# A change to a kernel

A Trainium2 kernel in raw Bass. Each change is traced through the code before it is run; then its result is given, and at the end why.

## The inputs

From the reference program:

~~~python
D_MODEL = 1024
BATCH = 1
SEQ = 512
DEPTH = 2
DEC_BATCH = 8
DEC_SEQ = 4
PAST_LEN = 4096
PAGE_SIZE = 128
HEAD_DIM = 64
N_HEADS = D_MODEL // HEAD_DIM
N_KV_HEADS_A = 4
WINDOW_A = 128
DILATED_GROUPS = ((128, 1), (512, 4), (2048, 16))
N_GROUPS_B = len(DILATED_GROUPS)
BLOCK = 128
NUM_BUCKETS = 32
MAX_DISTANCE = 2048
D_FF = ((8 * D_MODEL // 3 + 127) // 128) * 128
ALPHA = (2 * DEPTH) ** 0.25
BETA = (8 * DEPTH) ** -0.25
LN_EPS = 1e-5
NEG_INF = -1e30
N_LAYERS_A = (DEPTH + 1) // 2
N_LAYERS_B = DEPTH // 2
QKV_A = (N_HEADS + 2 * N_KV_HEADS_A) * HEAD_DIM
QKV_B = N_GROUPS_B * 3 * N_HEADS * HEAD_DIM
SCALE = HEAD_DIM ** -0.5
kernel_name = "hybrid_swa_sink_dilated_macaron_deepnorm_step"
_drawn_inputs = setup_inputs
def setup_inputs(seed: int = 0) -> dict:
    key = jax.random.key(seed)
    ks = jax.random.split(key, 20)
    f32 = jnp.float32
    nrm = lambda k, shape, scale: jax.random.normal(k, shape, f32) * scale
    lb_a = min(WINDOW_A, PAST_LEN)
    lb_b = [min(w, PAST_LEN) for (w, _) in DILATED_GROUPS]
    return {
        "x_prompt": nrm(ks[0], (BATCH, SEQ, D_MODEL), 1.0),
        "x_sample": nrm(ks[1], (DEC_BATCH, DEC_SEQ, D_MODEL), 1.0),
        "cache_a_kv": nrm(ks[2], (N_LAYERS_A, DEC_BATCH, lb_a, 2, N_KV_HEADS_A, HEAD_DIM), 1.0),
        "cache_b1_kv": nrm(ks[3], (N_LAYERS_B, DEC_BATCH, lb_b[0], 2, N_HEADS, HEAD_DIM), 1.0),
        "cache_b2_kv": nrm(ks[4], (N_LAYERS_B, DEC_BATCH, lb_b[1], 2, N_HEADS, HEAD_DIM), 1.0),
        "cache_b3_kv": nrm(ks[5], (N_LAYERS_B, DEC_BATCH, lb_b[2], 2, N_HEADS, HEAD_DIM), 1.0),
        "rel_bias_table": nrm(ks[6], (NUM_BUCKETS, N_HEADS), 0.3),
        "ln_gain": 1.0 + nrm(ks[7], (DEPTH, 3, D_MODEL), 0.02),
        "ln_bias": nrm(ks[8], (DEPTH, 3, D_MODEL), 0.02),
        "ffn_w_gate": nrm(ks[9], (DEPTH, 2, D_MODEL, D_FF), D_MODEL ** -0.5),
        "ffn_w_up": nrm(ks[10], (DEPTH, 2, D_MODEL, D_FF), D_MODEL ** -0.5),
        "ffn_w_down": nrm(ks[11], (DEPTH, 2, D_FF, D_MODEL), BETA * D_FF ** -0.5),
        "attn_a_w_qkv": nrm(ks[12], (N_LAYERS_A, D_MODEL, QKV_A), D_MODEL ** -0.5),
        "attn_a_w_o": nrm(ks[13], (N_LAYERS_A, N_HEADS * HEAD_DIM, D_MODEL), BETA * (N_HEADS * HEAD_DIM) ** -0.5),
        "attn_a_sinks": nrm(ks[14], (N_LAYERS_A, N_HEADS), 0.5),
        "attn_b_w_qkv": nrm(ks[15], (N_LAYERS_B, D_MODEL, QKV_B), D_MODEL ** -0.5),
        "attn_b_w_o": nrm(ks[16], (N_LAYERS_B, N_HEADS * HEAD_DIM, D_MODEL), BETA * (N_HEADS * HEAD_DIM) ** -0.5),
    }
def setup_inputs(seed=0):
    import zlib
    import numpy as np
    out = dict(_drawn_inputs(seed))
    spreads = {}
    factors = {'rel_bias_table': 2.83, 'attn_a_sinks': 8.0}
    for name, (base, spread) in spreads.items():
        noise = np.random.default_rng([zlib.crc32(name.encode()), seed]).standard_normal(out[name].shape)
        drawn = base * np.exp(spread * noise) if base else spread * noise
        out[name] = __import__('jax').numpy.asarray(drawn.astype(out[name].dtype))
    for name, factor in factors.items():
        out[name] = (out[name] * factor).astype(out[name].dtype)
    return out
~~~

## The kernel

This version passes the check below. Parts that the changes do not touch are left out, as marked.

~~~python
from contextlib import ExitStack
import numpy as np
import concourse.bass as bass
from concourse import mybir
F32 = mybir.dt.float32
F32R = mybir.dt.float32r
ALU = mybir.AluOpType
ACT = mybir.ActivationFunctionType
AX_X = mybir.AxisListType.X
P = 128
D_MODEL = 1024
KC = D_MODEL // P
# ... lines 13 to 16 left out
TOK = SEQ + SAMPLE
HALF = TOK // 2
D_FF = ((8 * D_MODEL // 3 + 127) // 128) * 128
FC = D_FF // P
FU = FC // 2
# ... lines 22 to 82 left out
def build(nc, t, o):
# ... lines 84 to 86 left out
    with ExitStack() as ctx:
# ... lines 88 to 103 left out
        xh = sb("xh", [P, KC, TOK], F32R)
        xl = sb("xl", [P, KC, TOK], F32R)
        raw = [sb(f"raw{i}", [P, FU, P]) for i in range(RAW)]
        wh = [sb(f"wh{i}", [P, FU, P], F32R) for i in range(2)]
        wl = [sb(f"wl{i}", [P, FU, P], F32R) for i in range(2)]
        ident = sb("ident", [P, P])
# ... lines 110 to 189 left out
        bank = [ctx.enter_context(nc.psum_tensor(f"bank{i}", [P, 512], F32)) for i in range(8)]
        raw_in = [sem(f"raw_in{i}") for i in range(RAW)]
        wh_rdy, wl_rdy = sem("wh_rdy"), sem("wl_rdy")
        mm_done = sem("mm_done")
# ... lines 194 to 199 left out
        ln_msq, ln_dev, ln_rs, ln_nrm, ln_xh = (sem("ln_" + n) for n in ("msq", "dev", "rs", "nrm", "xh"))
# ... lines 201 to 259 left out
        def acc(s, h):
            return bank[2 * s + h][:, 0:HALF]
        halves = [slice(0, HALF), slice(HALF, TOK)]
# ... lines 263 to 291 left out
        def skewed(eng, n_pairs, stages):
            last = max(lag for _, lag in stages)
# ... lines 294 to 312 left out
        count = {"kt": [0, 0], "ss": [0, 0], "cp": 0, "v": 0}
        for r in runs:
            r.kt_before, r.ss_before, r.cp_after, r.cp0 = [], [], [], count["cp"]
            for i, (gi, g, kind, p_) in enumerate(r.items):
                b = i % 2
                r.kt_before.append(count["kt"][b])
                r.ss_before.append(count["ss"][b])
                count["ss"][b] += 16
                if kind == "k":
                    count["kt"][b] += 16
                if kind == "v":
                    count["v"] += 16
                else:
                    count["cp"] += 1
                r.cp_after.append(count["cp"])
            r.kt_total, r.ss_total, r.v_total, r.cp_total = list(count["kt"]), list(count["ss"]), count["v"], count["cp"]
# ... lines 329 to 429 left out
        def _(sp):
            sp.dma_start(ident[:], t["c_ident"]).then_inc(cst_ld, 16)
# ... lines 432 to 570 left out
            def load_decode(layer):
                L = LAYER[layer]
                D = L["D"]
                sp.wait_ge(d_zero, 2 * layer + 1)
                for k in range(2):
                    sp.dma_start(D["qn"][k * SAMPLE:(k + 1) * SAMPLE], q_d[layer]).then_inc(d_qn, 16)
                def load_cached(x, which):
                    n, g, taus = x.what
                    slot_free(x)
                    sp.dma_start(D["kv"][x.slot][:], cached(layer, n, g, taus[0], which)).then_inc(d_kv[x.slot], 16)
                for p_ in range(L["end"]):
                    if keys_at(L, p_):
                        load_cached(keys_at(L, p_), 0)
                    for x in L["kn"][2 * p_:2 * p_ + 2]:
                        load_new(layer, x, 0)
                    if values_at(L, p_):
                        load_cached(values_at(L, p_), 1)
                    for i, x in enumerate(L["vn"]):
                        if p_ == new_value_at(L, i):
                            load_new(layer, x, 1)
            peeled = 0
            for ph in phases:
                if ph is qkv[0]:
                    load_qkv_a(ph, range(RAW))
                    load_bias(pass_a)
                    load_qkv_a(ph, range(RAW, ph.units))
                elif ph.kind == "qkv":
                    if not peeled:
                        load_first(ph)
                    load_bias(pass_b[2 * ph.run.rnd + (ph.run.items[0][1] > 0)])
                    n0 = 4 * ph.run.rnd + 2 * (ph.run.items[0][1] > 0)
                    keep_small(1, n0, n0 + 2)
                    keep_small(0, n0, n0 + 2)
                    load_units(ph, 1)
                else:
                    if ph is down[0, 0]:
                        load_norms()
                        repeat_lines()
                    if ph.kind == "down" and ph.l == 0:
                        load_decode_constants(ph.f)
                    load_units(ph, peeled)
                peeled = int(ph.kind == "qkv")
                if peeled:
                    load_first(ph.next)
                if ph is qkv[0]:
                    load_decode(0)
                if ph is qkv[1, 1, 1]:
                    load_decode(1)
            for b in range(NBLK + 1):
                sp.wait_ge(out_ca, b + 1)
                sp.wait_ge(out_cv, b + 1)
                if b < NBLK:
                    sp.dma_start(o["y_prompt"][0, b * P:(b + 1) * P, :], yout[:, b, :]).then_inc(out_done, 16)
                else:
                    sp.dma_start(o["y_sample"].rearrange("n t d -> (n t) d"), yout[0:SAMPLE, NBLK, :]).then_inc(out_done, 16)
            for f in range(2 * DEPTH):
                sp.wait_ge(copy_done[f], 16 * RAW * (UP_ITS + DOWN_ITS))
            sp.wait_ge(copy_done[2 * DEPTH], 16 * 2 * 4)
            sp.wait_ge(new_done, 16 * 4)
            sp.wait_ge(v_out, count["v"])
            for b in range(2):
                sp.wait_ge(kt_out[b], count["kt"][b])
                sp.wait_ge(ss_out[b], count["ss"][b])
            sp.wait_ge(out_done, 16 * (NBLK + 1))
        @block.tensor
        def _(pe):
            def gemm(slot, ks, hi, lo, s, hs, start, stop):
                for k in ks:
                    for h in hs:
                        a = acc(s, h)
                        pe.matmul(a, wl[slot][:, k, :], hi(k)[:, halves[h]], start=start and k == 0, stop=False)
                        pe.matmul(a, wh[slot][:, k, :], lo(k)[:, halves[h]], start=False, stop=False)
                        last = pe.matmul(a, wh[slot][:, k, :], hi(k)[:, halves[h]], start=False, stop=stop and k == ks[-1])
                return last
            def x_hi_(k):
                return xh[:, k, :]
            def x_lo_(k):
                return xl[:, k, :]
            def unit(ph, it, j):
                pe.wait_ge(wl_rdy, it * RAW + (ph.u0 + j + 5))
# ... lines 651 to 666 stand in the diff
            def centre(n):
                for h in range(2):
                    pe.wait_ge(z_add[h], KC * n + 1)
                    mm = pe.matmul(bank[4 + h][:, 0:HALF], ones_c[:], z[:, 0, halves[h]], start=True, stop=True)
                mm.then_inc(c_mm, 1)
            def stats(n, m, hs=(0, 1)):
                for h in hs:
                    if m:
                        pe.wait_ge(z_add[h], KC * n + m + 1)
                    else:
                        pe.wait_ge(z0_rdy, n + 1)
                    pe.matmul(bank[4 + h][:, 0:HALF], ones[:], z[:, m, halves[h]], start=m == 0, stop=m == KC - 1)
                for h in hs:
                    pe.wait_ge(sq_rdy, sq_count(n, m, h))
                    mm = pe.matmul(bank[6 + h][:, 0:HALF], ones[:], sqb[m % 2][:, halves[h]], start=m == 0, stop=m == KC - 1)
                mm.then_inc(st_read, 1)
            def acc_ready(ph, n, m):
                if m < 2:
                    pe.wait_ge(acc_free[m], ph.t0 // 2 + 2)
                else:
                    pe.wait_ge(z_add[1], KC * n + m - 1)
            def project_down(ph, n):
                def part(i, hs, ks=range(FU)):
                    m, u = i // 2, i % 2
                    return gemm(u, ks, lambda k: hh[:, u * FU + k, :], lambda k: hl[:, u * FU + k, :], m % 2, hs, u == 0, u == 1)
                def weights_ready(i):
                    pe.wait_ge(wl_rdy, ph.u0 + i + 5)
                    pe.wait_ge(hl_rdy, FC * ph.ffn + (FC if i % 2 else FU) + 2)
                for i in range(14):
                    weights_ready(i)
                    if i % 2 == 0:
                        acc_ready(ph, n, i // 2)
                    part(i, (0, 1)).then_inc(mm_done, 1)
                    if i == 2:
                        centre(n)
                    if i == 5:
                        stats(n, 0)
                    if i >= 5 and i % 2:
                        stats(n, (i - 3) // 2)
                weights_ready(14)
                acc_ready(ph, n, 7)
                part(14, (0,))
                weights_ready(15)
                part(15, (0,)).then_inc(half_done, 1)
                stats(n, 6)
                part(14, (1,), range(5))
# ... lines 713 to 718 stand in the diff
                    return gemm(i % 2, ks, x_hi_, x_lo_, i % 2, hs, True, ks[-1] == KC - 1)
                for i in range(6):
                    pe.wait_ge(wl_rdy, ph.u0 + i + 5)
                    acc_ready(ph, n, i)
                    if i == 1:
                        part(i, (0, 1), range(4))
                        centre(n)
                        part(i, (0, 1), range(4, KC)).then_inc(mm_done, 1)
                    else:
                        part(i, (0, 1)).then_inc(mm_done, 1)
                    if i >= 4:
                        stats(n, 2 * i - 8)
                        stats(n, 2 * i - 7)
                for i in (6, 7):
                    pe.wait_ge(wl_rdy, ph.u0 + i + 5)
                    acc_ready(ph, n, i)
                    mm = part(i, (0,))
                mm.then_inc(half_done, 1)
                stats(n, 4)
                stats(n, 5)
                part(6, (1,)).then_inc(mm_done, 1)
                stats(n, 6, (0,))
# ... lines 741 to 746 stand in the diff
                    pe.transpose(bank[4 + b][:, c * P:(c + 1) * P], R["st"][b][:, c * P:(c + 1) * P], ident[:])
                pe.transpose(bank[6 + b][0:SAMPLE, 0:P], R["st"][b][:, SEQ:TOK], ident[:]).then_inc(tr_done, 1)
            def qkv_run(ph, n):
                r = ph.run
                def turn(it, j):
                    pe.wait_ge(acc_free[(j - 1) % 2], it * 2 + ((ph.t0 + j - 1) // 2 + 3))
                    pe.wait_ge(tr_free[(j - 1) % 2], it * 2 + ((r.tr0 + j - 1) // 2 + 2))
                    tokens_major(r.R, (j - 1) % 2)
                if ph.paired:
                    first_units(ph, n)
                for j in range(RAW):
                    if j > 1 or not ph.paired:
                        unit(ph, 0, j)
                    if j:
                        turn(0, j)
                with pe.Fori(1, ph.units // RAW) as it:
                    for j in range(RAW):
                        unit(ph, it, j)
                        turn(it, j)
                turn(ph.units // RAW, 0)
            def attention(ps, run):
                R = ps.R
                all_read(run.ph)
                pe.wait_ge(qk_cp, run.cp_total)
                for b in range(2):
                    pe.wait_ge(tr_free[b], (run.tr0 + run.n) // 2 + 2)
                def scores(i, blk):
                    b = blk % 2
                    pe.wait_ge(qs_rdy, i * 4 + (ps.u0 + blk + 1))
                    pe.wait_ge(sm_done, i * 4 + (ps.u0 + blk + 1))
                    for hd in range(2):
                        if ps.dilated:
                            for g in range(2):
                                rhs = R["k"][g][:, bass.ds(i, 1), blk * P:(blk + 1) * P].rearrange("p o n -> p (o n)")
                                c = hd * 256 + g * P
                                mm = pe.matmul(bank[b][:, c:c + P], R["qs"][b][:, 2 * g + hd, :], rhs, start=True, stop=True)
                        else:
                            c0 = first_col(ps, blk)
                            kt_ = i // 4 if ps is pass_a else i
                            rhs = R["k"][0][:, bass.ds(kt_, 1), (blk - 1) * P + c0:(blk + 1) * P].rearrange("p o n -> p (o n)")
                            mm = pe.matmul(bank[b][:, hd * 256 + c0:(hd + 1) * 256], R["qs"][b][:, hd, :], rhs, start=True, stop=True)
                    mm.then_inc(sc_done, 1)
                def turn(i, blk):
                    b = blk % 2
                    pe.wait_ge(ex_done, i * 4 + (ps.u0 + blk + 1))
                    pe.wait_ge(ptc_done, i * 4 + (ps.u0 + blk + 1))
                    for hd in range(2):
                        for kb in range(first_col(ps, blk) // P, 2):
                            c = hd * 256 + kb * P
                            mm = pe.transpose(bank[4 + b][:, c:c + P], R["st"][b][:, c:c + P], ident[:])
                    mm.then_inc(pt_done, 1)
                def values(i, blk):
                    b = blk % 2
                    pe.wait_ge(ptc_done, i * 4 + (ps.u0 + blk + 3))
                    pe.wait_ge(oev_done, i * 4 + (ps.u0 + blk + 1))
                    vt = i // 4 if ps is pass_a else i
                    for hd in range(2):
                        kbs = range(first_col(ps, blk) // P, 2)
                        for kb in kbs:
                            if ps.dilated:
                                src = R["v"][kb][:, blk, bass.ds(vt * P, P)]
                            else:
                                src = R["v"][0][:, blk - 1 + kb, bass.ds(vt * P, P)]
                            c = hd * 256 + kb * P
                            mm = pe.matmul(bank[2 + b][:, hd * P:(hd + 1) * P], R["kt"][b][:, c:c + P], src,
                                           start=kb == kbs[0], stop=kb == kbs[-1])
                    mm.then_inc(pv_done, 1)
                skewed(pe, ps.pairs, [(scores, 0), (turn, 1), (values, 2)])
                end = ps.u0 + ps.units
                pe.wait_ge(sm_done, end + 2)
                pe.wait_ge(ptc_done, end + 2)
                pe.wait_ge(oev_done, end + 2)
            def outputs_a():
                for b in range(NBLK):
                    pe.wait_ge(ow_rdy, b + 1)
                for p_ in range(PAIRS):
                    if p_ >= 2:
                        pe.wait_ge(ot_v, p_ - 1)
                    for b in range(NBLK):
                        mm = pe.transpose(bank[6 + p_ % 2][:, b * P:(b + 1) * P], RA["o"][0][:, b, p_ * P:(p_ + 1) * P], ident[:])
                    mm.then_inc(ot_done, 1)
            def outputs_b(r):
                pe.wait_ge(ow_rdy, NBLK + 8 * (r + 1))
                for p_ in range(4):
                    if p_:
                        pe.wait_ge(ot_v, PAIRS + 4 * r + p_)
                    for y in range(2):
                        for b in range(NBLK):
                            mm = pe.transpose(bank[6 + y][:, b * P:(b + 1) * P], RB["o"][y][:, b, p_ * P:(p_ + 1) * P], ident[:])
                    mm.then_inc(ot_done, 1)
            def decode(layer):
# ... lines 838 to 854 left out
                def scores_by_row(T):
# ... lines 856 to 859 left out
                    for g in range(G):
                        mm = pe.transpose(bank[4][:, g * P:(g + 1) * P], D["s"][:, g, T * P:(T + 1) * P], ident[:])
                    mm.then_inc(d_st, 1)
                def probs_by_key(T):
# ... lines 864 to 867 left out
                    for g in range(G):
                        mm = pe.transpose(bank[5][:, g * P:(g + 1) * P], D["sm"][T % 2][:, g * P:(g + 1) * P], ident[:])
# ... lines 870 to 895 left out
                for p_ in range(PAIRS):
                    src = D["qn"][0:SAMPLE, 0, :] if layer == 0 else D["ot"][0:SAMPLE, :]
                    mm = pe.transpose(bank[4][:, p_ * SAMPLE:(p_ + 1) * SAMPLE], src[:, p_ * P:(p_ + 1) * P], ident[0:SAMPLE, 0:SAMPLE])
# ... lines 899 to 907 left out
            for c in range(KC):
                if c >= 4:
                    pe.wait_ge(ln_aff, c - 3)
                for b in range(NBLK):
                    pe.transpose(bank[c % 4][:, b * P:(b + 1) * P], xin[:, b, c * P:(c + 1) * P], ident[:])
                pe.transpose(bank[4 + c % 4][:, 0:SAMPLE], xsin[:, c * P:(c + 1) * P], ident[0:SAMPLE, 0:SAMPLE]).then_inc(init_t, 1)
# ... lines 914 to 945 left out
            for b in range(NBLK + 1):
# ... lines 947 to 951 left out
                for c in range(KC):
                    mm = pe.transpose(bank[2 * (b % 2) + c // 4][0:w, (c % 4) * P:(c % 4 + 1) * P], z[:, c, b * P:b * P + w], ident[:])
# ... lines 954 to 970 left out
        def stage_tile(eng, copy, r, i):
# ... lines 972 to 980 left out
            else:
                u0, u1 = HALF // 4, (SEQ - HALF) // 4
                v = st[:, 0:SEQ].rearrange("p (c u) -> p c u", c=4)
                copy(v[:, :, 0:u0], acc(s, 0).rearrange("p (u c) -> p c u", c=4))
                copy(v[:, :, u0:u0 + u1], acc(s, 1)[:, 0:SEQ - HALF].rearrange("p (u c) -> p c u", c=4))
                copy(st[:, SEQ:TOK], acc(s, 1)[:, SEQ - HALF:HALF]).then_inc(acc_free[s], 1)
# ... lines 987 to 1003 left out
        def _(act):
            def split(ph, i, j, it):
                act.wait_ge(raw_in[j], it * (16 * ph.dmas) + (ph.land0[j] + 16 * ph.dmas))
                act.wait_ge(mm_done, i + (ph.u0 + 1))
                act.copy(wh[j % 2][:, 0:ph.chunks, :], raw[j][:, 0:ph.chunks, :]).then_inc(wh_rdy, 1)
# ... lines 1009 to 1015 left out
            def centre(n):
                act.wait_ge(c_mm, n + 1)
                act.copy(rstd[:, halves[0]], bank[4][:, 0:HALF])
                act.copy(rstd[:, halves[1]], bank[5][:, 0:HALF]).then_inc(c_rdy, 1)
# ... lines 1020 to 1030 left out
            def mean_square(n, h):
                act.wait_ge(st_read, sq_count(n, KC - 1, h))
                act.activation(sqb[0][:, halves[h]], bank[4 + h][:, 0:HALF], ACT.Square).then_inc(ln_msq, 1)
# ... lines 1034 to 1036 left out
            def affine(n, h, q, last):
                act.wait_ge(ln_nrm, 8 * n + 4 * h + q + 1)
                for c in (2 * q, 2 * q + 1):
                    v = z[:, c, halves[h]]
                    if not last:
                        act.activation(xh[:, c, halves[h]], v, ACT.Identity, bias=shift[:, n, c:c + 1], scale=gain[:, n, c:c + 1])
# ... lines 1043 to 1083 left out
            def high(k, c):
                act.wait_ge(ln_aff, KC * k + c + 1)
                act.copy(xh[:, c, :], z[:, c, :]).then_inc(x_hi, 1)
# ... lines 1087 to 1123 left out
            def outputs_a():
                for p_ in range(PAIRS):
                    act.wait_ge(ot_done, p_ + 1)
                    act.copy(xh[:, p_, 0:SEQ], bank[6 + p_ % 2][:]).then_inc(ot_a, 1)
            def keep_high(r):
                act.wait_ge(ot_v, PAIRS + 4 * (r + 1))
                act.copy(xh[:, 4 * r:4 * r + 4, 0:SEQ], RB["at"][:]).then_inc(sp_h, 1)
# ... lines 1131 to 1141 left out
            def decode(layer):
# ... lines 1143 to 1186 left out
                act.copy(xh[:, :, SEQ:TOK], bank[4][:, 0:KC * SAMPLE].rearrange("p (c s) -> p c s", c=KC)).then_inc(d_ta, 1)
# ... lines 1188 to 1235 left out
        def _(dve):
            steps = {"cmb": 0}
            def split(ph, i, j, it):
                dve.wait_ge(wh_rdy, i + (ph.u0 + 1))
                v = wh[j % 2][:, 0:ph.chunks, :]
# ... lines 1241 to 1263 left out
            def spread(n, h):
                dve.wait_ge(ln_msq, 2 * n + h + 1)
                r = rstd[:, halves[h]]
                dve.scalar_tensor_tensor(r, bank[6 + h][:, 0:HALF], LN_EPS, sqb[0][:, halves[h]], ALU.add, ALU.subtract).then_inc(ln_rs, 1)
                dve.wait_ge(ln_rs, 2 * (2 * n + h) + 1)
                dve.reciprocal(r, r).then_inc(ln_rs, 1)
            def deviate(n, h, q):
                m = bank[4 + h][:, None, 0:HALF].to_broadcast([P, 2, HALF])
                dve.tensor_tensor(pair(h, q), pair(h, q), m, ALU.subtract).then_inc(ln_dev, 1)
            def scale(n, h, q):
# ... lines 1274 to 1276 left out
                r = rstd[:, None, halves[h]].to_broadcast([P, 2, HALF])
                dve.tensor_tensor(pair(h, q), pair(h, q), r, ALU.mult).then_inc(ln_nrm, 1)
            def low(n, h, q):
                dve.wait_ge(ln_xh, 8 * n + 4 * h + q + 1)
                c = slice(2 * q, 2 * q + 2)
                dve.tensor_tensor(xl[:, c, halves[h]], pair(h, q), xh[:, c, halves[h]].bitcast(F32), ALU.subtract).then_inc(x_lo[h], 2)
# ... lines 1283 to 1330 left out
            def low_first(c):
                dve.wait_ge(x_hi, c + 1)
                for h in range(2):
                    dve.tensor_tensor(xl[:, c, halves[h]], z[:, c, halves[h]], xh[:, c, halves[h]].bitcast(F32), ALU.subtract).then_inc(x_lo[h], 1)
# ... lines 1335 to 1394 left out
            def outputs_a():
                for p_ in range(PAIRS):
                    dve.wait_ge(ot_a, p_ + 1)
                    dve.tensor_tensor(xl[:, p_, 0:SEQ], bank[6 + p_ % 2][:], xh[:, p_, 0:SEQ].bitcast(F32), ALU.subtract).then_inc(ot_v, 1)
            def keep_low(r):
                dve.wait_ge(sp_h, r + 1)
                dve.tensor_tensor(xl[:, 4 * r:4 * r + 4, 0:SEQ], RB["at"][:], xh[:, 4 * r:4 * r + 4, 0:SEQ].bitcast(F32), ALU.subtract).then_inc(sp_l, 1)
# ... lines 1402 to 1413 left out
            def decode(layer):
# ... lines 1415 to 1544 left out
                dve.tensor_tensor(xl[:, :, SEQ:TOK], v, xh[:, :, SEQ:TOK].bitcast(F32), ALU.subtract).then_inc(d_tv, 1)
# ... lines 1546 to 1594 left out
        def _(pool):
# ... lines 1596 to 1761 left out
def kernel(**inputs):
# ... lines 1763 to 1776 left out
    return tuple(r.results[0][f"out_{name}"] for name, _ in _OUTS)
~~~

## The check

Each version is built for the chip and then run in the instruction-level simulator with its race detector on. The run must end, and the outputs must be finite and agree with the reference within bounds. A version can fail by a data race, a semaphore race, a deadlock, NaN or inf, wrong values, a read of memory that it has not written, or a refusal by the build. The simulator fills memory that was never written with NaN and refuses most reads of bytes that still belong to an earlier tile.

## Change 1, to the kernel above

~~~diff
--- before.py
+++ after.py
@@ -651,16 +651,23 @@
                 pe.wait_ge(acc_free[j % 2], it * 2 + (ph.t0 // 2 + j // 2 + 2))
                 gemm(j % 2, range(KC), x_hi_, x_lo_, j % 2, (0, 1), True, True).then_inc(mm_done, 1)
             def first_units(ph, n):
+                if n:
+                    keep_busy(0, 12)
                 for j in range(2):
                     pe.wait_ge(wl_rdy, ph.u0 + j + 5)
                     pe.wait_ge(acc_free[j], ph.t0 // 2 + 2)
                 for h in range(2):
+                    if h and n:
+                        keep_busy(6, 20)
                     for k in range(KC):
                         pe.wait_ge(x_lo[h], KC * n + k + 1)
                         for j in range(2):
                             mm = gemm(j, [k], x_hi_, x_lo_, j, (h,), True, k == KC - 1)
                             if h == 1 and k == KC - 1:
                                 mm.then_inc(mm_done, 1)
+            def keep_busy(b, count):
+                for _ in range(count):
+                    pe.matmul(bank[b][:, 0:P], ident[:], ident[:], start=True, stop=True)
             def all_read(ph):
                 for s in range(2):
                     pe.wait_ge(acc_free[s], (ph.t0 + ph.tiles) // 2 + 2)
@@ -713,6 +720,7 @@
                 stats(n, 7, (0,))
                 part(14, (1,), range(5, FU)).then_inc(mm_done, 1)
                 part(15, (1,)).then_inc(mm_done, 1)
+                keep_busy(0, 10)
                 stats(n, 7, (1,))
             def project_wo(ph, n):
                 def part(i, hs, ks=range(KC)):
@@ -741,6 +749,7 @@
                 stats(n, 7, (0,))
                 part(7, (1,)).then_inc(mm_done, 1)
                 stats(n, 6, (1,))
+                keep_busy(0, 16)
                 stats(n, 7, (1,))
             def tokens_major(R, b):
                 for c in range(NBLK):
~~~

### Trace

1. Hunk 1 (`first_units`): when `n` is non-zero, `keep_busy(0, 12)` goes ahead of all waits and `keep_busy(6, 20)` between h=0 and h=1. The helper is added, writing `bank[b][:, 0:P]` from `ident`. Hunk 2 (`project_down`): `keep_busy(0, 10)` before `stats(n, 7, (1,))`. Hunk 3 (`project_wo`): `keep_busy(0, 16)` at the same place. Banks touched: 0 and 6, columns 0:128. No semaphore is incremented or awaited.

2. Operands. `ident` is `[P, P]` F32 in SBUF, so the matmul is K=128, M=128, N=128. The output is F32 in one bank, 512 of 2048 bytes. PE already reads `ident` in the `xin` transposes before any project phase, and no printed line writes it after its load. `ones` against `z` is the same kind of matmul. Legal, and the bytes are written.

3. Who owns bank 0? `acc(s, h)` is `bank[2*s+h]`, so bank 0 is slot 0, h=0, with HALF = 544/2 = 272 columns. Columns 0:128 are live accumulator space. Each insertion must therefore follow the last reader of slot 0, h=0.

4. `project_down` tail. Tiles i=12,13 give m=6, slot 0, banks 0 and 1. Tiles 14,15 give m=7, slot 1, banks 2 and 3. Could the add for m=6, h=0 still be reading bank 0 at `keep_busy(0, 10)`? Earlier on the same queue, `stats(n, 6)` runs `pe.wait_ge(z_add[h], KC * n + m + 1)` with h=0: z_add[0] >= 8n+7. That count means z for m=6, h=0 is complete, so the accumulator has been consumed. The add itself is left out, but the count agrees with `acc_ready`: m=2 reuses slot 0 at 8n+1, one add after m=0.

5. Open groups. `start=True` clears has_written over all of bank 0 on the written quadrants, as the Trainium skill's PSUM page says, so an open group there would lose its partial sum. At that point `part(14, (1,), ...)` and `part(15, (1,))` target bank 3 and are finished; `stats` groups live in banks 4 to 7. The open bank 5 and bank 7 groups are separate zero regions. Nothing is lost.

6. `project_wo` tail. i=6 is slot 0 and i=7 is slot 1. The h=0 parts signal `half_done`, then `part(6, (1,))` goes to bank 1. `stats(n, 6, (0,))` awaits z_add[0] >= 8n+7 before the insertion, so bank 0 has been read. `part(7, (1,))` is bank 3. Sixteen matmuls in bank 0 meet no reader.

7. `first_units` start, n=1 for example. The insertion precedes `acc_free[j]`. Does that wait protect something in bank 0? Between the project phase and this point the last printed bank 0 user is m=6, h=0, already covered by z_add[0] >= 7 for project 0. Later PE writes there are filler. The layer norm work reads banks 4/5 (`centre`, `mean_square`, `deviate`) and 6/7 (`spread`). Older `stage_tile` or score reads of bank 0 precede acc_ready's waits in the project phase. The dummy values never reach a reader, since `gemm` at k=0 starts with `start=True` on the same queue, and PE matmuls complete in program order.

8. `keep_busy(6, 20)`. Bank 6 holds the sum of squares for h=0, read by `spread(n, 0)`. Before the insertion the h=0 loop has reached k=7 and waited x_lo[0] >= 8n+8. Initial `low_first` gives 8; each norm adds 4 × 2 = 8, so for n=1 the value 16 needs norm 0's last `low` at h=0. That waits `ln_xh`, which follows `ln_nrm` from `scale`, which uses the reciprocal. The reciprocal waits `ln_rs` incremented by the very instruction that reads bank 6. For n=5 the value is 48, the same chain. `spread(n, 1)` reads bank 7, `deviate` reads 4 and 5, so work still running for h=1 stays off bank 6.

9. Is an accumulation open in bank 6 or needed later? Its stop came at m=7, h=0, and the next use is a new `start=True` or a transpose, both PE writes in order. The h=0 groups of `gemm` sit closed in banks 0 and 2 and are untouched.

10. Could `first_units` follow attention with `n` set, where transposes in bank 6 are read by ACT and DVE? The setting of `paired` is left out; likely it marks a phase after a norm.

11. Deadlock: the additions wait on nothing and move no wait. After the last `project_down`, final transposes overwrite banks 0 to 3 on the same queue.

12. Forecast: a pass. The riskiest access is bank 6 between the halves, closed by `pe.wait_ge(x_lo[h], KC * n + k + 1)` at h=0, k=7. Some doubt remains for omitted lines.

Verdict before the run: it passes the check (chance of passing: 90 in 100).

### Result

The version passed the check. It also gave the right result on a Trainium2 chip.

## Why change 1 passed

A near version failed with a data race:

~~~text
RaceCondition: Single-core race (core 0)
READ(sb_wh0) without proper synchronization with prior op WRITE(sb_wh0) which is Activation instruction #144, but this READ is only synchronized with Activation instructions through #141.
Prior Instruction I-14233 : ACT TensorCopy wait:S[mm_done]>=61 out=[dt.float32r@sb_wh0_set:[[1408, 128], [1, 1024]]] in=[dt.float32@sb_raw0_set:[[1408, 128], [1, 1024]]]  update:S[wh_rdy]++1
Current Instruction I-3357 :  PE Matmult out=[dt.float32@bank0_set:[[512, 128], [1, 272]]] in=[dt.float32r@sb_xh_set:[[4352, 128], [1, 272]], dt.float32r@sb_wh0_set:[[1408, 128], [1, 128]]] start_tensor_calc=True stop_tensor_calc=True tile_size=(128, 128) tile_position=(0, 0) 
~~~

From that version to this one:

~~~diff
--- before.py
+++ after.py
@@ -668,5 +668,5 @@
             def keep_busy(b, count):
                 for _ in range(count):
-                    pe.matmul(bank[b][:, 0:HALF], wh[0][:, 0, :], xh[:, 0, 0:HALF], start=True, stop=True)
+                    pe.matmul(bank[b][:, 0:P], ident[:], ident[:], start=True, stop=True)
             def all_read(ph):
                 for s in range(2):
~~~

The fillers could break on what they read or on what they overwrite. For reads, `pe.matmul(bank[b][:, 0:P], ident[:], ident[:], ...)` uses `ident`, a constant that no printed line rewrites after its load.

The near version read `wh[0][:, 0, :]` and `xh[:, 0, 0:HALF]`. ACT refills `wh[0]` after `act.wait_ge(mm_done, i + (ph.u0 + 1))`, and real tiles read it only after `wl_rdy`. The filler in the message has no such wait for the refill, and its read comes after the tile whose `mm_done` releases the buffer. The message shows this: PE I-3357 reads wh0 into bank0 with 272 columns, synchronized through ACT #141, while #144 (I-14233, waiting for `mm_done>=61`) writes it. The call site is not named. It is one of the bank 0 calls, likely one after a phase's last slot-0 tile.

For writes, bank 0 is dead by `z_add[0] >= 8n+7`, awaited in `stats(n, 6...)`. Bank 6 is dead by `pe.wait_ge(x_lo[h], KC * n + k + 1)` at h=0, k=7, which lies behind `spread(n - 1, 0)`, n being that of `first_units`. The next real groups begin with `start=True`.

The deciding rule comes from the code and the message: a read of a recycled buffer must come before the increment that releases the buffer, or wait for the refill and come before the next release, even if the result is discarded.

The trace in hindsight. The forecast was right. Step 2 covers the operand that the near version got wrong, but briefly; steps 4, 6 and 8 close the overwritten banks. Recounted: HALF 272, `z_add[0]` 8n+7, `x_lo[0]` 16 for n=1 and 48 for n=5. One index is false: step 8 names the reader of bank 6 as `spread(n, 0)` under the n of `first_units`, but x_lo[0] at 8n+8 is reached by norm n-1, so the reader is `spread(n - 1, 0)` (norm 0 for n=1, as the step's own example has it), and likewise `spread(n - 1, 1)` for bank 7. The argument is not changed by this. Step 2 rests on the unprinted wait for the `ident` load, step 4 on the unprinted add, step 8 on the unprinted waits of `scale` and the unprinted increment of `ln_xh`. Step 7's older readers of bank 0 and step 10's meaning of `paired` are partly guesses. The pass settles these doubts for the simulator's race detector, and the chip run gave the right result.

To carry over. When filler matmuls are added to keep TensorE busy, check their operands against every buffer refill as if the result mattered, and check that the last reader of the bank they overwrite is behind a wait already passed on that queue.
